# GpSimd rotation-table builder: renormalisation and the per-sequence sample slots at the end of `table(i)`

A Trainium2 kernel in raw Bass, reviewed for correctness before it was run.

## The reference

~~~python
import math, functools
import jax, jax.numpy as jnp
from jax import lax
import numpy as np
D_MODEL = 2048
BATCH = 1
SEQ = 256
DEPTH = 1
DEC_BATCH = 8
DEC_SEQ = 8
PAST_LEN = 2048
PAGE_SIZE = 128
MIX = D_MODEL
HEAD_DIM = 64
ATT_WIDTH = MIX // 2
N_HEADS = ATT_WIDTH // HEAD_DIM
SSM_WIDTH = MIX // 4
SSM_GROUP = 16
N_SSM_GROUPS = SSM_WIDTH // SSM_GROUP
SSM_STATE = 64
CONV_CH = MIX // 4
CONV_K = 3
ATT_PATTERNS = ((128, 1), (512, 4), (2048, 16))
ATT_SPAN = 128
ATT_BLOCK = 128
ATT_MAX_WINDOW = 2048
D_FF = -(-8 * D_MODEL // (3 * 256)) * 256
IN_COLS = 3 * ATT_WIDTH + SSM_WIDTH + 3 * CONV_CH
SPLITS = (ATT_WIDTH, 2 * ATT_WIDTH, 3 * ATT_WIDTH, 3 * ATT_WIDTH + SSM_WIDTH,
          3 * ATT_WIDTH + SSM_WIDTH + CONV_CH, 3 * ATT_WIDTH + SSM_WIDTH + 2 * CONV_CH)
DT_MIN = 0.001
DT_MAX = 0.1
RMS_EPS = 1e-6
NEG = -1e30
kernel_name = 'hymba_s5_shortconv_dilated_swa_step'
def rmsnorm(x, g):
    xf = x.astype(jnp.float32)
    y = xf * lax.rsqrt(jnp.mean(xf * xf, axis=-1, keepdims=True) + RMS_EPS)
    return (y * g.astype(jnp.float32)).astype(x.dtype)
def to_streams(t, d):
    b, s = t.shape[:2]
    t = t.reshape((b, s // d, d) + t.shape[2:])
    t = jnp.moveaxis(t, 2, 1)
    return t.reshape((b * d, s // d) + t.shape[3:])
def from_streams(t, b, d):
    n, l = t.shape[:2]
    t = t.reshape((b, d, l) + t.shape[2:])
    t = jnp.moveaxis(t, 1, 2)
    return t.reshape((b, l * d) + t.shape[3:])
def band_attention(q, k, v):
    n, l = q.shape[:2]
    nb = -(-l // ATT_BLOCK)
    lp = nb * ATT_BLOCK
    pad = ((0, 0), (0, lp - l), (0, 0), (0, 0))
    q, k, v = [jnp.pad(t, pad).reshape(n, nb, ATT_BLOCK, N_HEADS, HEAD_DIM) for t in (q, k, v)]
    def with_prev(t):
        prev = jnp.pad(t[:, :-1], ((0, 0), (1, 0), (0, 0), (0, 0), (0, 0)))
        return jnp.concatenate([prev, t], axis=2)
    kb, vb = with_prev(k), with_prev(v)
    s = jnp.einsum('nbqhd,nbkhd->nbhqk', q, kb) * (HEAD_DIM ** -0.5)
    qi = jnp.arange(ATT_BLOCK)[:, None]
    kj = jnp.arange(2 * ATT_BLOCK)[None, :]
    dist = qi + ATT_BLOCK - kj
    blk = jnp.arange(nb)[:, None, None]
    valid = (dist >= 0) & (dist <= ATT_SPAN) & ((blk > 0) | (kj >= ATT_BLOCK))
    s = jnp.where(valid[None, :, None], s, NEG)
    lse = jax.nn.logsumexp(s, axis=-1)
    p = jnp.exp(s - lse[..., None])
    o = jnp.einsum('nbhqk,nbkhd->nbqhd', p, vb).reshape(n, lp, N_HEADS, HEAD_DIM)[:, :l]
    lse = jnp.moveaxis(lse, 2, 3).reshape(n, lp, N_HEADS)[:, :l]
    return o, lse
def combine_branches(outs, lses):
    w = jax.nn.softmax(jnp.stack(lses, axis=0), axis=0)
    return jnp.einsum('pbsh,pbshd->bshd', w, jnp.stack(outs, axis=0))
def dilated_attention_prompt(q, k, v):
    b = q.shape[0]
    outs, lses = [], []
    for _, d in ATT_PATTERNS:
        o, lse = band_attention(to_streams(q, d), to_streams(k, d), to_streams(v, d))
        outs.append(from_streams(o, b, d))
        lses.append(from_streams(lse, b, d))
    return combine_branches(outs, lses)
def dilated_attention_sample(q, k, v, kv_buf):
    t = q.shape[1]
    w_buf = kv_buf.shape[1]
    k_all = jnp.concatenate([kv_buf[:, :, 0].astype(jnp.float32), k], axis=1)
    v_all = jnp.concatenate([kv_buf[:, :, 1].astype(jnp.float32), v], axis=1)
    steps = jnp.arange(ATT_SPAN + 1)
    outs, lses = [], []
    for _, d in ATT_PATTERNS:
        idx = w_buf + jnp.arange(t)[:, None] - steps[None, :] * d
        valid = idx >= 0
        idx = jnp.maximum(idx, 0)
        kg = k_all[:, idx]
        vg = v_all[:, idx]
        s = jnp.einsum('bthd,btkhd->bthk', q, kg) * (HEAD_DIM ** -0.5)
        s = jnp.where(valid[None, :, None, :], s, NEG)
        lse = jax.nn.logsumexp(s, axis=-1)
        p = jnp.exp(s - lse[..., None])
        outs.append(jnp.einsum('bthk,btkhd->bthd', p, vg))
        lses.append(lse)
    return combine_branches(outs, lses)
def ssm_mixer(u, p, h0):
    f32 = jnp.float32
    bt, l, _ = u.shape
    uf = u.astype(f32).reshape(bt, l, N_SSM_GROUPS, SSM_GROUP)
    a_re = p['ssm_a_re'].astype(f32)
    a_im = p['ssm_a_im'].astype(f32)
    dt = jnp.exp(p['ssm_log_dt'].astype(f32))[:, None]
    mag = jnp.exp(a_re * dt)
    ang = a_im * dt
    ab_re, ab_im = mag * jnp.cos(ang), mag * jnp.sin(ang)
    den = a_re * a_re + a_im * a_im
    nr, ni = ab_re - 1.0, ab_im
    cf_re = (nr * a_re + ni * a_im) / den
    cf_im = (ni * a_re - nr * a_im) / den
    b_re, b_im = p['ssm_b_re'].astype(f32), p['ssm_b_im'].astype(f32)
    bb_re = cf_re[..., None] * b_re - cf_im[..., None] * b_im
    bb_im = cf_re[..., None] * b_im + cf_im[..., None] * b_re
    x_re = jnp.einsum('blgc,gnc->blgn', uf, bb_re)
    x_im = jnp.einsum('blgc,gnc->blgn', uf, bb_im)
    a_re_b = jnp.broadcast_to(ab_re, x_re.shape)
    a_im_b = jnp.broadcast_to(ab_im, x_re.shape)
    def comb(e1, e2):
        ar1, ai1, br1, bi1 = e1
        ar2, ai2, br2, bi2 = e2
        return (ar2 * ar1 - ai2 * ai1, ar2 * ai1 + ai2 * ar1,
                ar2 * br1 - ai2 * bi1 + br2, ar2 * bi1 + ai2 * br1 + bi2)
    pr, pi, h_re, h_im = lax.associative_scan(comb, (a_re_b, a_im_b, x_re, x_im), axis=1)
    if h0 is not None:
        s_re = h0[0].astype(f32)[:, None]
        s_im = h0[1].astype(f32)[:, None]
        h_re, h_im = h_re + pr * s_re - pi * s_im, h_im + pr * s_im + pi * s_re
    c_re, c_im = p['ssm_c_re'].astype(f32), p['ssm_c_im'].astype(f32)
    y = (jnp.einsum('blgn,gcn->blgc', h_re, c_re) - jnp.einsum('blgn,gcn->blgc', h_im, c_im)
         + p['ssm_d'].astype(f32) * uf)
    y = jax.nn.gelu(y.reshape(bt, l, SSM_WIDTH))
    y = y * jax.nn.sigmoid(y @ p['ssm_w_glu'].astype(f32) + p['ssm_b_glu'].astype(f32))
    return y.astype(u.dtype), h_re[:, -1], h_im[:, -1]
def conv_mixer(h, gb, gc, w_conv, buf):
    u = gc * h
    l = u.shape[1]
    if buf is None:
        prefix = jnp.zeros((u.shape[0], CONV_K - 1, u.shape[2]), u.dtype)
    else:
        prefix = buf.astype(u.dtype)
    up = jnp.concatenate([prefix, u], axis=1)
    y = sum(w_conv[j] * up[:, j:j + l] for j in range(CONV_K))
    return gb * y, up[:, -(CONV_K - 1):]
def trunk_layer(x, p, attend, conv_buf, ssm_h0):
    bt, l, _ = x.shape
    xn = rmsnorm(x, p['g_mix_norm'])
    z = xn @ p['w_in']
    q, k, v, u, h, gb, gc = jnp.split(z, SPLITS, axis=-1)
    heads = lambda t: t.reshape(bt, l, N_HEADS, HEAD_DIM).astype(jnp.float32)
    q, k, v = heads(q), heads(k), heads(v)
    o_att = attend(q, k, v).reshape(bt, l, ATT_WIDTH).astype(x.dtype)
    y_ssm, h_re, h_im = ssm_mixer(u, p, ssm_h0)
    y_conv, conv_state = conv_mixer(h, gb, gc, p['conv_w'], conv_buf)
    g = p['g_out']
    mixed = jnp.concatenate([
        rmsnorm(o_att, g[:ATT_WIDTH]),
        rmsnorm(y_ssm.astype(x.dtype), g[ATT_WIDTH:ATT_WIDTH + SSM_WIDTH]),
        rmsnorm(y_conv.astype(x.dtype), g[ATT_WIDTH + SSM_WIDTH:])], axis=-1)
    x = x + mixed @ p['w_out']
    xn = rmsnorm(x, p['g_ffn_norm'])
    x = x + (jax.nn.silu(xn @ p['w_gate']) * (xn @ p['w_up'])) @ p['w_down']
    return x, k, v, conv_state, h_re, h_im
def setup_inputs(seed: int = 0) -> dict:
    key = jax.random.key(seed)
    ks = jax.random.split(key, 26)
    f32 = jnp.float32
    nrm = lambda k, shape, scale: scale * jax.random.normal(k, shape, f32)
    gain = lambda k, shape: 1.0 + 0.02 * jax.random.normal(k, shape, f32)
    kv_buf = min(ATT_MAX_WINDOW, PAST_LEN)
    sshape = (DEPTH, N_SSM_GROUPS, SSM_STATE)
    a_im_init = jnp.pi * jnp.arange(SSM_STATE, dtype=f32)
    return {
        'x_prompt': nrm(ks[0], (BATCH, SEQ, D_MODEL), 1.0),
        'x_sample': nrm(ks[1], (DEC_BATCH, DEC_SEQ, D_MODEL), 1.0),
        'cache_kv': nrm(ks[2], (DEPTH, DEC_BATCH, kv_buf, 2, N_HEADS, HEAD_DIM), 1.0),
        'state_conv': nrm(ks[3], (DEPTH, DEC_BATCH, CONV_K - 1, CONV_CH), 1.0),
        'state_ssm_re': nrm(ks[4], (DEPTH, DEC_BATCH, N_SSM_GROUPS, SSM_STATE), 0.5),
        'state_ssm_im': nrm(ks[5], (DEPTH, DEC_BATCH, N_SSM_GROUPS, SSM_STATE), 0.5),
        'g_mix_norm': gain(ks[6], (DEPTH, D_MODEL)),
        'w_in': nrm(ks[7], (DEPTH, D_MODEL, IN_COLS), D_MODEL ** -0.5),
        'ssm_a_re': -0.5 + nrm(ks[8], sshape, 0.01),
        'ssm_a_im': a_im_init + nrm(ks[9], sshape, 0.01),
        'ssm_log_dt': jax.random.uniform(ks[10], (DEPTH, N_SSM_GROUPS), f32, math.log(DT_MIN), math.log(DT_MAX)),
        'ssm_b_re': nrm(ks[11], (DEPTH, N_SSM_GROUPS, SSM_STATE, SSM_GROUP), (2 * SSM_GROUP) ** -0.5),
        'ssm_b_im': nrm(ks[12], (DEPTH, N_SSM_GROUPS, SSM_STATE, SSM_GROUP), (2 * SSM_GROUP) ** -0.5),
        'ssm_c_re': nrm(ks[13], (DEPTH, N_SSM_GROUPS, SSM_GROUP, SSM_STATE), (2 * SSM_STATE) ** -0.5),
        'ssm_c_im': nrm(ks[14], (DEPTH, N_SSM_GROUPS, SSM_GROUP, SSM_STATE), (2 * SSM_STATE) ** -0.5),
        'ssm_d': nrm(ks[15], (DEPTH, N_SSM_GROUPS, SSM_GROUP), 1.0),
        'ssm_w_glu': nrm(ks[16], (DEPTH, SSM_WIDTH, SSM_WIDTH), SSM_WIDTH ** -0.5),
        'ssm_b_glu': nrm(ks[17], (DEPTH, SSM_WIDTH), 0.01),
        'conv_w': nrm(ks[18], (DEPTH, CONV_K, CONV_CH), CONV_K ** -0.5),
        'g_out': gain(ks[19], (DEPTH, MIX)),
        'w_out': nrm(ks[20], (DEPTH, MIX, D_MODEL), MIX ** -0.5),
        'g_ffn_norm': gain(ks[21], (DEPTH, D_MODEL)),
        'w_gate': nrm(ks[22], (DEPTH, D_MODEL, D_FF), D_MODEL ** -0.5),
        'w_up': nrm(ks[23], (DEPTH, D_MODEL, D_FF), D_MODEL ** -0.5),
        'w_down': nrm(ks[24], (DEPTH, D_FF, D_MODEL), D_FF ** -0.5),
        'g_final': gain(ks[25], (D_MODEL,)),
    }
def reference(x_prompt, x_sample, cache_kv, state_conv, state_ssm_re, state_ssm_im,
              g_mix_norm, w_in, ssm_a_re, ssm_a_im, ssm_log_dt, ssm_b_re, ssm_b_im,
              ssm_c_re, ssm_c_im, ssm_d, ssm_w_glu, ssm_b_glu, conv_w, g_out, w_out,
              g_ffn_norm, w_gate, w_up, w_down, g_final):
    n_keep = min(ATT_MAX_WINDOW, x_prompt.shape[1])
    xp, xs = x_prompt, x_sample
    kv_p, conv_p, sre_p, sim_p = [], [], [], []
    kv_s, conv_s, sre_s, sim_s = [], [], [], []
    for i in range(DEPTH):
        p = {'g_mix_norm': g_mix_norm[i], 'w_in': w_in[i], 'ssm_a_re': ssm_a_re[i],
             'ssm_a_im': ssm_a_im[i], 'ssm_log_dt': ssm_log_dt[i], 'ssm_b_re': ssm_b_re[i],
             'ssm_b_im': ssm_b_im[i], 'ssm_c_re': ssm_c_re[i], 'ssm_c_im': ssm_c_im[i],
             'ssm_d': ssm_d[i], 'ssm_w_glu': ssm_w_glu[i], 'ssm_b_glu': ssm_b_glu[i],
             'conv_w': conv_w[i], 'g_out': g_out[i], 'w_out': w_out[i],
             'g_ffn_norm': g_ffn_norm[i], 'w_gate': w_gate[i], 'w_up': w_up[i], 'w_down': w_down[i]}
        xp, k, v, c_state, h_re, h_im = trunk_layer(xp, p, dilated_attention_prompt, None, None)
        kv_p.append(jnp.stack([k[:, -n_keep:], v[:, -n_keep:]], axis=2).astype(x_prompt.dtype))
        conv_p.append(c_state)
        sre_p.append(h_re)
        sim_p.append(h_im)
        attend = functools.partial(dilated_attention_sample, kv_buf=cache_kv[i])
        xs, k, v, c_state, h_re, h_im = trunk_layer(xs, p, attend, state_conv[i],
                                                    (state_ssm_re[i], state_ssm_im[i]))
        kv_s.append(jnp.stack([k, v], axis=2).astype(cache_kv.dtype))
        conv_s.append(c_state)
        sre_s.append(h_re)
        sim_s.append(h_im)
    y_prompt = rmsnorm(xp, g_final)
    y_sample = rmsnorm(xs, g_final)
    return (y_prompt, y_sample,
            jnp.stack(kv_p), jnp.stack(conv_p), jnp.stack(sre_p), jnp.stack(sim_p),
            jnp.stack(kv_s), jnp.stack(conv_s), jnp.stack(sre_s), jnp.stack(sim_s))
_drawn_inputs = setup_inputs
def setup_inputs(seed=0):
    import zlib
    import numpy as np
    out = dict(_drawn_inputs(seed))
    spreads = {}
    factors = {'ssm_a_re': 13.363,
     'ssm_b_glu': 21.388,
     'g_out': 3.851,
     'g_ffn_norm': 4.931,
     'g_final': 7.387}
    for name, (base, spread) in spreads.items():
        noise = np.random.default_rng([zlib.crc32(name.encode()), seed]).standard_normal(out[name].shape)
        drawn = base * np.exp(spread * noise) if base else spread * noise
        out[name] = __import__('jax').numpy.asarray(drawn.astype(out[name].dtype))
    for name, factor in factors.items():
        out[name] = (out[name] * factor).astype(out[name].dtype)
    return out
~~~

## The kernel before

This version passed the check below.

Parts that the change does not touch are left out, as marked.

~~~python
import math
from contextlib import ExitStack
import concourse.bass as bass
import numpy as np
from concourse import mybir
ALU = mybir.AluOpType
ACT = mybir.ActivationFunctionType
AX = mybir.AxisListType
F32 = mybir.dt.float32
F32R = mybir.dt.float32r
I32 = mybir.dt.int32
ds = bass.ds
P = 128
D_MODEL, SEQ, DEC_BATCH, DEC_SEQ, PAST_LEN = 2048, 256, 8, 8, 2048
NT = SEQ + DEC_BATCH * DEC_SEQ
KT = D_MODEL // P
N_HEADS, HEAD_DIM = 16, 64
ATT_WIDTH = N_HEADS * HEAD_DIM
SSM_WIDTH = CONV_CH = 512
SSM_GROUP, SSM_STATE = 16, 64
N_GROUPS = SSM_WIDTH // SSM_GROUP
ST = N_GROUPS * SSM_STATE // P
D_FF = 5632
FT = D_FF // P
IN_COLS = 5120
ZT = IN_COLS // P
EPS = 1e-6
NEG = -1e30
SCALE = HEAD_DIM ** -0.5
PATTERNS = ((128, 1), (512, 4), (2048, 16))
ZQ, ZK, ZV, ZU, ZH, ZGB, ZGC = 0, 8, 16, 24, 28, 32, 36
NF = 8
NC = 4
SL = SEQ + DEC_BATCH * (DEC_SEQ + 1)
STEP1 = DEC_SEQ + 1
CL = (SEQ + 2) + DEC_BATCH * (DEC_SEQ + 2)
KEYS_OLD = 768
KEY_TILES = (KEYS_OLD + 512) // P
NKEYS = KEY_TILES * P + DEC_BATCH * DEC_SEQ
UNIT = 1024
RAW, SPL = 4, 2
U_IN, U_DOWN = D_MODEL // 256, D_FF // 256
N_IN = IN_COLS // 512 * U_IN
N_OUT = D_MODEL // 512 * U_IN
N_GU = 2 * D_FF // 512 * U_IN
N_DN = D_MODEL // 512 * U_DOWN
# ... lines 47 to 53 left out
def constants():
    t = np.arange(P) % DEC_SEQ
    past = log_mask(multiplicity(PAST_LEN + t[:, None] - cache_positions()[None, :]))
    new = np.full((P, 2 * DEC_BATCH - 1, DEC_SEQ), NEG, np.float32)
    new[:, DEC_BATCH - 1] = log_mask(multiplicity(t[:, None] - np.arange(DEC_SEQ)[None, :]))
    q = np.arange(P)[:, None]
    first = log_mask(multiplicity(q - np.arange(P)[None, :]))
# ... lines 61 to 65 left out
C_ID, C_PAST = 0, P
C_NEW = C_PAST + KEY_TILES * P
C_PROMPT = C_NEW + (2 * DEC_BATCH - 1) * DEC_SEQ
C_KEEP = C_PROMPT + 3 * P
C_END = C_KEEP + SL
V_MIX, V_OUT, V_FFN, V_FIN, V_D, V_GLU, V_CW = 0, 16, 32, 48, 64, 68, 72
V_ARE, V_AIM, V_DT = 84, 100, 116
V_END = 132
# ... lines 74 to 89 left out
def build(nc, a, o):
    with ExitStack() as ctx:
# ... lines 92 to 106 left out
        END = H0 + 112640
        ZEND = H0 + ZT * NT * 4
# ... lines 109 to 115 left out
        var = keep.take("var", [P, NT])
        halo = keep.take("halo", [P, NC, 2 * DEC_BATCH])
        x1 = at("x1", [P, KT, NT], F32, X0)
        xh = at("xh", [P, KT, NT], F32R, XN0)
# ... lines 120 to 136 left out
        ptk = deadv.take("ptk", [P, KEY_TILES + 1, P])
        qbd = deadv.take("qbd", [P, DEC_BATCH, NF, 2 * DEC_SEQ])
        deadg = Region(H0 + ZGB * NT * 4, ZEND)
        sp = deadg.take("sp", [P, 2, 3 * P])
# ... lines 141 to 150 left out
        cmat = low.take("cmat", [P, 2, ST, 32])
        h0 = low.take("h0", [P, 2, ST, DEC_BATCH])
        ho = low.take("ho", [P, 2, ST, STEP1])
        par = low.take("par", [P, 30, ST])
# ... lines 155 to 179 left out
        ps = ctx.enter_context(nc.psum_tensor("ps", [P, 8, 512], F32))
# ... lines 181 to 190 left out
        S = {n: ctx.enter_context(nc.semaphore(n)) for n in names}
        RAW_IN = [S[f"raw_in{i}"] for i in range(RAW)]
        K_IN = [S[f"k_in{i}"] for i in range(4)]
        V_IN = [S[f"v_in{i}"] for i in range(KEY_TILES)]
        FREE = [S["free0"], S["free1"]]
        GEMMS = {"in": (a["w_in"], 0, IN_COLS // 1024, U_IN, 0),
# ... lines 197 to 199 left out
        PAIRS = 20
        NORMS = [(0, KT, V_MIX), (0, 8, V_OUT), (8, 4, V_OUT + 8), (12, 4, V_OUT + 12), (0, KT, V_FFN), (0, KT, V_FIN)]
# ... lines 202 to 222 left out
        def _(sy):
# ... lines 224 to 259 left out
            for c in range(NC):
                sy.dma_start(o["conv"][:, c, 2:18].rearrange("p (b j) -> p b j", j=2),
                             cu[:, c, SEQ + 2:CL].rearrange("p (b s) -> p b s", s=DEC_SEQ + 2)[:, :, DEC_SEQ:]) \
                    .then_inc(S["conv_stored"], 16)
            def cache(it, last):
                n = it * (2 * KEY_TILES)
                for r in range(2):
                    for j in range(KEY_TILES * r + 4, KEY_TILES * (r + 1) + (0 if last and r else 4)):
                        load_k(n, j)
                    if not (last and r):
                        for j in range(KEY_TILES * (r + 1), KEY_TILES * (r + 2)):
                            load_v(n, j)
# ... lines 272 to 289 left out
        def _(act):
# ... lines 291 to 334 left out
            with act.Fori(0, NC) as it:
                for r in range(2):
# ... lines 337 to 345 left out
                    act.wait_ge(S["s_max"], it * 2 + (r + 1))
                    act.activation(sall[:, r], sall[:, r], ACT.Exp, bias=smax[:, 1, r:r + 1], scale=SCALE,
                                   accum_out=smax[:, 2, r:r + 1]).then_inc(S["p_exp"], 1)
                    for e in range(2):
                        for t in range(2):
                            act.wait_ge(S["ps_max"], it * 4 + (2 * r + e + 1))
                            lo, hi = (0, P) if t == 0 else (P, 3 * P)
                            act.activation(sp[:, e, lo:hi], sp[:, e, lo:hi], ACT.Exp, bias=pmax[:, 1, 2 * e + t:2 * e + t + 1],
                                           scale=SCALE, accum_out=pmax[:, 2, 2 * e + t:2 * e + t + 1]).then_inc(S["pp_exp"], 1)
                    for g in range(3):
                        act.wait_ge(S["pt_done"], it * 6 + (3 * r + g + 1))
# ... lines 357 to 416 left out
        def _(dve):
# ... lines 418 to 457 left out
            def arr(i):
                return par[:, i, :]
            def round_to(out, x, scale):
                step(v.tensor_scalar(out, x, scale, 12582912.0, ALU.mult, ALU.add))
                step(v.tensor_scalar(out, out, -12582912.0, None, ALU.add))
            def exp(out, x, k, r):
# ... lines 464 to 476 left out
            DT, MAG, ANG = 0, 1, 2
# ... lines 478 to 492 left out
            SIN, COS = 14, 15
# ... lines 494 to 515 left out
            def cf(i):
                return par[:, i, :].rearrange("p (s a) -> p s a", a=1).to_broadcast([P, ST, 32])
            step(v.tensor_tensor(btmp[:, 0], bmat[:, 0], cf(9), ALU.mult))
            step(v.tensor_tensor(btmp[:, 1], bmat[:, 1], cf(10), ALU.mult))
# ... lines 520 to 526 left out
            dve.wait_ge(S["const_in"], 48)
            sam = cu[:, :, SEQ + 2:CL].rearrange("p c (b s) -> p c b s", s=DEC_SEQ + 2)
            zs = lambda t: z[:, t:t + NC, SEQ:NT].rearrange("p c (b s) -> p c b s", s=DEC_SEQ)
            step(v.memset(cu[:, :, 0:2], 0.0), wait=False)
            step(v.tensor_tensor(cu[:, :, 2:SEQ + 2], z[:, ZGC:ZGC + NC, 0:SEQ], z[:, ZH:ZH + NC, 0:SEQ], ALU.mult), wait=False)
# ... lines 532 to 535 left out
            for c in range(NC):
                cw = lambda j: vec[:, V_CW + 4 * j + c:V_CW + 4 * j + c + 1]
                step(v.tensor_scalar(ca[:, c, 0:n], cu[:, c, 0:n], cw(0), None, ALU.mult))
                for j in (1, 2):
                    step(v.scalar_tensor_tensor(out=ca[:, c, 0:n], in0=cu[:, c, j:n + j], scalar=cw(j), in1=ca[:, c, 0:n],
                                                op0=ALU.mult, op1=ALU.add))
            cas = ca[:, :, SEQ + 2:CL].rearrange("p c (b s) -> p c b s", s=DEC_SEQ + 2)
            step(v.tensor_tensor(z[:, ZH:ZH + NC, 0:SEQ], z[:, ZGB:ZGB + NC, 0:SEQ], ca[:, :, 0:SEQ], ALU.mult), wait=False)
            for c in range(NC):
                last = v.tensor_tensor(zs(ZH)[:, c], zs(ZGB)[:, c], cas[:, c, :, 0:DEC_SEQ], ALU.mult)
                if c < NC - 1:
                    step(last)
            last.then_inc(S["conv_done"], 1)
            dve.wait_ge(S["bt_done"], 2)
            for i in range(2):
                v.tensor_copy(bt[:, i].rearrange("p c n -> p (c n)"), ps[:, 6 + i, :]).then_inc(S["bt_moved"], 1)
            dve.wait_ge(S["conv_stored"], 16 * (1 + NC))
            with dve.Fori(0, NC) as it:
                step = Steps(dve, S["dve_step"])
                step.enter(it, 75)
                def scan(i):
                    b = i % 2
                    c_, s_ = tabc[:, b, :], tabs[:, b, :]
                    dve.wait_ge(S["tab_ready"], it * 4 + (i + 1))
                    dve.wait_ge(S["x_proj"], it * 4 + (i + 1))
                    xre, xim = ps[:, 6, 0:SL], ps[:, 7, 0:SL]
                    step(v.tensor_tensor(tm[:, 0], xre, c_, ALU.mult), wait=False)
                    step(v.tensor_tensor(tm[:, 1], xim, s_, ALU.mult), wait=False)
                    step(v.tensor_tensor(tm[:, 2], xim, c_, ALU.mult))
                    v.tensor_tensor(tm[:, 3], xre, s_, ALU.mult).then_inc(S["x_rot"], 1)
                    step(v.tensor_tensor(xr[:, 0], tm[:, 0], tm[:, 1], ALU.add))
                    dve.wait_ge(S["x_rot"], it * 4 + (i + 1))
# ... lines 568 to 570 left out
                    for a_ in range(2):
                        step(v.tensor_tensor_scan(gr[:, a_, :], dec[:, b, :], xr[:, a_, :], 0.0, ALU.mult, ALU.add), wait=a_ == 1)
                    step(v.tensor_tensor(tm[:, 0], gr[:, 0], c_, ALU.mult), wait=False)
                    step(v.tensor_tensor(tm[:, 1], gr[:, 1], s_, ALU.mult), wait=False)
                    step(v.tensor_tensor(tm[:, 2], gr[:, 0], s_, ALU.mult), wait=False)
                    step(v.tensor_tensor(tm[:, 3], gr[:, 1], c_, ALU.mult))
                    dve.wait_ge(S["c_done"], it * 4 + max(i - 1, 0))
                    step(v.tensor_tensor(hb[:, b, 0], tm[:, 0], tm[:, 1], ALU.subtract))
# ... lines 579 to 582 left out
                for r in range(2):
                    dve.wait_ge(S["pt_done"], it * 6)
                    for g in range(3):
# ... lines 586 to 589 left out
                        v.tensor_tensor(sall[:, r, 512 * g:512 * g + w], ps[:, b, 0:w], const[:, c0:c0 + w], ALU.add) \
                            .then_inc(S["s_masked"], 1)
                    new = C_NEW - P + 8 * (DEC_BATCH - 1 - r)
                    v.tensor_tensor(sall[:, r, KEY_TILES * P:NKEYS], ps[:, b, 256:320], const[:, ds(it * -16 + new, 64)], ALU.add) \
                        .then_inc(S["s_masked"], 1)
                    dve.wait_ge(S["s_masked"], it * 8 + (4 * r + 4))
                    step(v.tensor_reduce(smax[:, 0, r:r + 1], sall[:, r], AX.X, ALU.max))
                    v.tensor_scalar(smax[:, 1, r:r + 1], smax[:, 0, r:r + 1], -SCALE, None, ALU.mult).then_inc(S["s_max"], 1)
                    for e in range(2):
                        dve.wait_ge(S["ps_done"], it * 4 + (2 * r + e + 1))
                        if e == 0:
                            dve.wait_ge(S["ppt_done"], it * 4 + 2 * r)
                        v.tensor_tensor(sp[:, e], ps[:, score_bank("p", r, e), 0:3 * P], const[:, C_PROMPT - P:C_PROMPT + 2 * P], ALU.add) \
                            .then_inc(S["ps_masked"], 1)
                        dve.wait_ge(S["ps_masked"], it * 4 + (2 * r + e + 1))
                        step(v.tensor_reduce(pmax[:, 0, 2 * e:2 * e + 1], sp[:, e, 0:P], AX.X, ALU.max), wait=False)
                        step(v.tensor_reduce(pmax[:, 0, 2 * e + 1:2 * e + 2], sp[:, e, P:3 * P], AX.X, ALU.max))
                        v.tensor_scalar(pmax[:, 1, 2 * e:2 * e + 2], pmax[:, 0, 2 * e:2 * e + 2], -SCALE, None, ALU.mult) \
                            .then_inc(S["ps_max"], 1)
                    dve.wait_ge(S["p_exp"], it * 2 + (r + 1))
                    step(v.reciprocal(smax[:, 3, r:r + 1], smax[:, 2, r:r + 1]))
                    v.tensor_scalar(sall[:, r], sall[:, r], smax[:, 3, r:r + 1], None, ALU.mult).then_inc(S["p_norm"], 1)
                    dve.wait_ge(S["pp_exp"], it * 8 + (4 * r + 4))
                    step(v.reciprocal(pmax[:, 3, :], pmax[:, 2, :]))
                    for e in range(2):
                        step(v.tensor_scalar(sp[:, e, 0:P], sp[:, e, 0:P], pmax[:, 3, 2 * e:2 * e + 1], None, ALU.mult), wait=False)
                        v.tensor_scalar(sp[:, e, P:3 * P], sp[:, e, P:3 * P], pmax[:, 3, 2 * e + 1:2 * e + 2], None, ALU.mult) \
                            .then_inc(S["pp_norm"], 1)
                    scan(2 * r)
                    dve.wait_ge(S["o_done"], it * 2 + (r + 1))
                    for e in range(2):
                        src = ps[64 * e:64 * e + 64, 4, 0:P].rearrange("p (f n) -> p f n", f=NF)[:, :, 8 * e:8 * e + 8]
                        v.tensor_copy(z[64 * e:64 * e + 64, 0:NF, ds(it * 16 + (SEQ + 8 * r), 8)], src).then_inc(S["o_moved"], 1)
                    scan(2 * r + 1)
                dve.wait_ge(S["c_done"], it * 4 + 4)
                yb = z[:, ds(it + ZU, 1), :].rearrange("p a n -> p (a n)")
                step(v.scalar_tensor_tensor(out=yb[:, 0:SEQ], in0=us[:, 0:SEQ], scalar=dcol[:], in1=ps[:, 5, 0:SEQ],
                                            op0=ALU.mult, op1=ALU.add), wait=False)
                tail = lambda x: x.rearrange("p (b s) -> p b s", s=STEP1)[:, :, 1:]
                v.scalar_tensor_tensor(out=yb[:, SEQ:NT].rearrange("p (b s) -> p b s", s=DEC_SEQ), in0=tail(us[:, SEQ:SL]),
                                       scalar=dcol[:], in1=tail(ps[:, 5, SEQ:SL]), op0=ALU.mult, op1=ALU.add).then_inc(S["y_acc"], 1)
                step.leave(NC)
            for c in range(NC):
                dve.wait_ge(S["glu_sig"], c + 1)
                if c == 0:
                    dve.wait_ge(S["glu_done"], NC)
                if c == NC - 1:
                    dve.wait_ge(S["glu_in"], 32)
                    dve.wait_ge(S["po_moved"], 2 * NC)
                v.tensor_tensor(z[:, ZU + c, :], z[:, ZU + c, :], ysig[:, c, :], ALU.mult) \
                    .then_inc(S["y_step"] if c < NC - 1 else S["mixed_done"], 1)
            dve.wait_ge(S["y_step"], NC - 1)
            dve.wait_ge(S["mixed_done"], 1)
            for k in (1, 2, 3):
                norm(k)
            def x_out(which, it, g):
                _, first, _, units, _ = GEMMS[which]
                dve.wait_ge(S["unit_done"], it * (2 * units) + (SPL + first + units * (g + 1)))
                t = x1[:, ds(it * 8 + 4 * g, 4), :]
                v.tensor_tensor(t, ps[:, 4 * g:4 * g + 4, 0:NT], t, ALU.add).then_inc(FREE[g], 1)
            def x_pair(which, it, first):
                units = GEMMS[which][3]
                for j in range(2 * units):
                    split(which, it, j)
                    if j == 1 and not first:
                        x_out(which, it - 1, 1)
                    if j == units + 1:
                        x_out(which, it, 0)
            x_pair("out", 0, True)
            x_pair("out", 1, False)
            x_out("out", 1, 1)
            for g in range(2):
                dve.wait_ge(FREE[g], 1 + 7)
            norm(4)
            def gate(it):
                dve.wait_ge(FREE[0], it + (1 + 7 + 1))
                dve.wait_ge(S["unit_done"], it * (2 * U_IN) + (SPL + N_IN + N_OUT + 2 * U_IN))
                t = hm[:, ds(it * 4, 4), :]
                v.tensor_tensor(t, ps[:, 4:8, 0:NT], t, ALU.mult).then_inc(FREE[1], 1)
            def h_low(it):
                dve.wait_ge(S["h_hi"], it + 1)
                v.tensor_tensor(hl[:, ds(it * 4, 4), :], hm[:, ds(it * 4, 4), :], hh[:, ds(it * 4, 4), :].bitcast(F32), ALU.subtract) \
                    .then_inc(S["h_lo"], 1)
            def gu_pair(it, first):
                for j in range(2 * U_IN):
                    split("gu", it, j)
                    if j == 1 and not first:
                        gate(it - 1)
                    if j == 5 and not first:
                        h_low(it - 1)
            gu_pair(0, True)
            with dve.Fori(1, D_FF // 512) as it:
                gu_pair(it, False)
            gate(D_FF // 512 - 1)
            h_low(D_FF // 512 - 1)
            x_pair("dn", 0, True)
            x_pair("dn", 1, False)
            x_out("dn", 1, 1)
            for g in range(2):
                dve.wait_ge(FREE[g], 1 + PAIRS)
            norm(5)
        @block.gpsimd
        def _(pool):
            g_ = nc.gpsimd
            step = Steps(pool, S["pool_step"])
            pool.wait_ge(S["vp_moved"], 6)
            pool.wait_ge(S["kv_stored"], 16)
            step(g_.memset(qbd[:], 0.0))
            for e in range(2):
                for b in range(DEC_BATCH):
                    g_.tensor_copy(qbd[64 * e:64 * e + 64, b, :, 8 * e:8 * e + 8],
                                   z[64 * e:64 * e + 64, ZQ:ZQ + NF, SEQ + 8 * b:SEQ + 8 * b + 8]).then_inc(S["qbd_ready"], 1)
                pool.wait_ge(S["qbd_ready"], DEC_BATCH * (e + 1))
            step(g_.memset(us[:], 0.0))
            pool.wait_ge(S["bt_moved"], 2)
            pool.wait_ge(S["conv_stored"], 16 * (1 + NC))
            before = step.done
            with pool.Fori(0, NC) as it:
                step = Steps(pool, S["pool_step"])
                step.done = before
                step.enter(it, 252)
                def apart():
                    pool.wait_ge(S["kv_stored"], 16)
                def heads(r):
                    pool.wait_ge(S["po_done"], it * 4 + 2 * r)
                    apart()
                    for dst, t in ((qs, ZQ), (ks, ZK)):
                        step(g_.tensor_copy(dst[:].rearrange("p (a n) -> p a n", a=1), z[:, ds(it * 2 + (t + r), 1), 0:SEQ]), wait=False)
                    g_.tensor_copy(vs[:], vp[:, :, ds(it * (2 * P) + r * P, P)]).then_inc(S["q_static"], 1)
                def table(i):
                    b = i % 2
                    pool.wait_ge(S["ssm_h"], it * 4 + max(i - 1, 0))
                    apart()
                    c_, s_ = tabc[:, b, :], tabs[:, b, :]
                    column = lambda k: par[:, k, ds(it * 4 + i, 1)]
                    step(g_.tensor_copy(c_[:, 0:1], column(15)), wait=False)
                    step(g_.tensor_copy(s_[:, 0:1], column(14)), wait=False)
                    step(g_.tensor_copy(magc[:], column(1)))
                    k = 1
                    while k < SEQ:
                        ck_, sk_ = (x[:, k - 1:k].to_broadcast([P, k]) for x in (c_, s_))
                        step(g_.tensor_tensor(ptmp[:, 0, 0:k], c_[:, 0:k], ck_, ALU.mult), wait=False)
                        step(g_.tensor_tensor(ptmp[:, 1, 0:k], s_[:, 0:k], sk_, ALU.mult), wait=False)
                        step(g_.tensor_tensor(ptmp[:, 2, 0:k], c_[:, 0:k], sk_, ALU.mult), wait=False)
                        step(g_.tensor_tensor(ptmp[:, 3, 0:k], s_[:, 0:k], ck_, ALU.mult))
                        step(g_.tensor_tensor(c_[:, k:2 * k], ptmp[:, 0, 0:k], ptmp[:, 1, 0:k], ALU.subtract), wait=False)
                        step(g_.tensor_tensor(s_[:, k:2 * k], ptmp[:, 2, 0:k], ptmp[:, 3, 0:k], ALU.add))
                        k *= 2
                    q0, q1 = (ptmp[:, 2 * j:2 * j + 2, :].rearrange("p a n -> p (a n)") for j in range(2))
                    step(g_.tensor_tensor(q0, c_[:, 0:SEQ], c_[:, 0:SEQ], ALU.mult), wait=False)
                    step(g_.tensor_tensor(q1, s_[:, 0:SEQ], s_[:, 0:SEQ], ALU.mult))
                    step(g_.tensor_tensor(q0, q0, q1, ALU.add))
                    step(g_.tensor_tensor(dec[:, b, :], const[:, C_KEEP - P:C_END - P], magc[:].to_broadcast([P, SL]), ALU.mult), wait=False)
                    step(g_.tensor_scalar(q0, q0, -0.5, 1.5, ALU.mult, ALU.add))
                    step(g_.tensor_tensor(c_[:, 0:SEQ], c_[:, 0:SEQ], q0, ALU.mult), wait=False)
                    step(g_.tensor_tensor(s_[:, 0:SEQ], s_[:, 0:SEQ], q0, ALU.mult))
                    apart()
                    for x, one in ((c_, 1.0), (s_, 0.0)):
                        slots = x[:, SEQ:SL].rearrange("p (b s) -> p b s", s=STEP1)
                        first = x[:, 0:DEC_SEQ].rearrange("p (a s) -> p a s", a=1).to_broadcast([P, DEC_BATCH, DEC_SEQ])
                        step(g_.tensor_copy(slots[:, :, 1:], first), wait=False)
                        last = g_.memset(slots[:, :, 0:1], one)
                        if one:
                            step(last, wait=False)
                    last.then_inc(S["tab_ready"], 1)
                pool.wait_ge(S["y_acc"], it)
                apart()
                ub = z[:, ds(it + ZU, 1), :].rearrange("p a n -> p (a n)")
                step(g_.tensor_copy(us[:, 0:SEQ], ub[:, 0:SEQ]), wait=False)
                step(g_.tensor_copy(us[:, SEQ:SL].rearrange("p (b s) -> p b s", s=STEP1)[:, :, 1:],
                                    ub[:, SEQ:NT].rearrange("p (b s) -> p b s", s=DEC_SEQ)), wait=False)
                step(g_.tensor_copy(bs[:].rearrange("p a (c n) -> p a c n", c=1), bt[:, :, ds(it, 1), :]), wait=False)
                step(g_.tensor_copy(dcol[:], vec[:, ds(it + V_D, 1)]), wait=False)
                g_.tensor_copy(cs[:], cmat[:, :, ds(it * 4, 4), :]).then_inc(S["ssm_static"], 1)
                heads(0)
                table(0)
                table(1)
                heads(1)
                table(2)
                table(3)
                step.leave(NC)
        @block.tensor
        def _(pe):
            t_ = nc.tensor
            pe.sem_inc(S["unit_done"], SPL)
            pe.sem_inc(S["free0"], 1)
            pe.sem_inc(S["free1"], 1)
            pe.sem_inc(S["k_used"], 4)
            pe.sem_inc(S["v_used"], KEY_TILES)
            def sum_squares(k):
                for c in range(NORMS[k][1] // 4):
                    q = tiles_before(k) // 4 + c
                    pe.wait_ge(S["sq_ready"], q + 1)
                    for i in range(4):
                        t_.matmul(ps[:, 7, 0:NT], ones[:], sq[:, q % 2, i, :], start=(c == 0 and i == 0),
                                  stop=(4 * c + i == NORMS[k][1] - 1)).then_inc(S["sq_used"], 1)
            def product(which, ah, al, ready):
                _, first, pairs, units, before = GEMMS[which]
                with pe.Fori(0, pairs) as it:
                    for g in range(2):
                        pe.wait_ge(FREE[g], it + (before + 1))
                        for j in range(units):
                            pe.wait_ge(S["w_lo"], it * (2 * units) + (RAW + first + g * units + j + 1))
                            slot = (g * units + j) % SPL
                            for kk in range(2):
                                k = 2 * j + kk
                                if ready and g == 0:
                                    ready(k)
                                for n in range(4):
                                    out = ps[:, 4 * g + n, 0:NT]
                                    w = slice(512 * kk + P * n, 512 * kk + P * n + P)
                                    t_.matmul(out, whi[:, slot, w], ah[:, k, :], start=(k == 0), stop=False)
                                    t_.matmul(out, whi[:, slot, w], al[:, k, :], start=False, stop=False)
                                    last = t_.matmul(out, wlo[:, slot, w], ah[:, k, :], start=False, stop=(k == 2 * units - 1))
                            last.then_inc(S["unit_done"], 1)
            pe.wait_ge(S["ones_set"], 1)
            sum_squares(0)
            product("in", xh, xl, lambda k: pe.wait_ge(S["m_lo"], k + 1))
            for g in range(2):
                pe.wait_ge(FREE[g], 1 + IN_COLS // 1024)
            pe.wait_ge(S["const_in"], 48)
            for c in range(6):
                cols = slice(P * (c // 2), P * (c // 2) + P) if c < 4 else slice(SEQ, NT)
                for i in range(4):
                    f = 4 * (c % 2) + i
                    last = t_.transpose(ps[0:(P if c < 4 else 64), c, P * i:P * i + P], z[:, ZV + f, cols], ident[:])
                last.then_inc(S["vpt_done"], 1)
            pe.wait_ge(S["bt_ready"], 2)
            for i in range(2):
                for c in range(NC):
                    last = t_.transpose(ps[:, 6 + i, P * c:P * c + P], bmat[:, i, 4 * c:4 * c + 4, :].rearrange("p s n -> p (s n)"), ident[:])
                last.then_inc(S["bt_done"], 1)
            pe.wait_ge(S["bt_moved"], 2)
            pe.wait_ge(S["vp_moved"], 6)
            pe.wait_ge(S["qbd_ready"], 2 * DEC_BATCH)
            with pe.Fori(0, NC) as it:
                def score_free(key):
                    n = score_turn[key] - 2
                    if n < 0:
                        pe.wait_ge(S["ps_masked"], it * 4)
                        return
                    kind, r, g = next(k for k, m in score_turn.items() if m == n)
                    if kind == "s":
                        pe.wait_ge(S["sk_moved"], it * 8 + (4 * r + (g + 1 if g < 2 else 4)))
                    else:
                        pe.wait_ge(S["ps_masked"], it * 4 + (2 * r + g + 1))
                def turn_free(key):
                    n = turn[key] - 2
                    if n < 0:
                        pe.wait_ge(S["ppt_moved"], it * 4)
                        return
                    kind, r, g = next(k for k, m in turn.items() if m == n)
                    if kind == "sq":
                        pe.wait_ge(S["s_masked"], it * 8 + (4 * r + (g + 1 if g < 2 else 4)))
                    elif kind == "pt":
                        pe.wait_ge(S["pt_moved"], it * 8 + (4 * r + (g + 1 if g < 2 else 4)))
                    else:
                        pe.wait_ge(S["ppt_moved"], it * 4 + (2 * r + g + 1))
                def scores(r, g):
                    score_free(("s", r, g))
                    b = score_bank("s", r, g)
                    q = lambda f: qbd[:, ds(it * 2 + r, 1), f, :].rearrange("p a n -> p (a n)")
                    for j in range(4 * g, min(4 * g + 4, KEY_TILES)):
                        n = KEY_TILES * r + j
                        pe.wait_ge(K_IN[n % 4], it * (16 * 2 * KEY_TILES // 4) + 16 * (n // 4 + 1))
                        for f in range(NF):
                            col = P * (j - 4 * g) + 16 * f
                            last = t_.matmul(ps[:, b, col:col + 16], kt[:, n % 4, P * f:P * f + P], q(f), start=True, stop=True)
                        last.then_inc(S["k_used"], 1)
                        if j == KEY_TILES - 2:
                            for f in range(NF):
                                t_.matmul(ps[0:64, b, 256 + 16 * f:272 + 16 * f], z[:, ZK + f, SEQ:NT], q(f), start=True, stop=True)
                def turn_scores(r, g):
                    turn_free(("sq", r, g))
                    b, k = turn_bank("sq", r, g), (3 * r + g) % 2
                    pe.wait_ge(S["sk_moved"], it * 8 + (4 * r + (g + 1 if g < 2 else 4)))
                    for i in range(4 if g < 2 else 2):
                        last = t_.transpose(ps[:, b, P * i:P * i + P], sk[:, k, P * i:P * i + P], ident[:])
                    if g == 2:
                        last = t_.transpose(ps[:, b, 256:320], sk[0:64, k, 256:384], ident[0:64, 0:64])
                    last.then_inc(S["sq_done"], 1)
                def prompt_scores(r):
                    pe.wait_ge(S["q_static"], it * 2 + (r + 1))
                    for e in range(2):
                        score_free(("p", r, e))
                        b, h = score_bank("p", r, e), slice(64 * e, 64 * e + 64)
                        t_.matmul(ps[:, b, 0:P], qs[h, 0:P], ks[h, 0:P], start=True, stop=True)
                        t_.matmul(ps[:, b, P:3 * P], qs[h, P:2 * P], ks[h, :], start=True, stop=True).then_inc(S["ps_done"], 1)
                def probabilities(r):
                    pe.wait_ge(S["p_norm"], it * 2 + (r + 1))
                    for g in range(3):
                        turn_free(("pt", r, g))
                        b = turn_bank("pt", r, g)
                        for i in range(4 if g < 2 else 2):
                            n = 4 * g + i
                            last = t_.transpose(ps[:, b, P * i:P * i + P], sall[:, r, P * n:P * n + P], ident[:])
                        if g == 2:
                            last = t_.transpose(ps[0:64, b, 256:384], sall[:, r, KEY_TILES * P:NKEYS], ident[:])
                        last.then_inc(S["pt_done"], 1)
                    pe.wait_ge(S["po_moved"], it * 2 + r)
                    for j in range(KEY_TILES + 1):
                        pe.wait_ge(S["pt_moved"], it * 8 + (4 * r + (j // 4 + 1 if j < KEY_TILES else 4)))
                        if j < KEY_TILES:
                            pe.wait_ge(V_IN[j], it * 32 + 16 * (r + 1))
                        for f in range(NF):
                            w = slice(P * f, P * f + P)
                            lhs, rhs = (vt[:, j, w], ptk[:, j, 16 * f:16 * f + 16]) if j < KEY_TILES else \
                                (vn[0:64, w], ptk[0:64, j, 16 * f:16 * f + 16])
                            last = t_.matmul(ps[:, 4, 16 * f:16 * f + 16], lhs, rhs, start=(j == 0 and f == 0),
                                             stop=(j == KEY_TILES), skip_group_check=True)
                        last.then_inc(S["v_used"] if j < KEY_TILES else S["o_done"], 1)
                def prompt_probabilities(r):
                    for e in range(2):
                        pe.wait_ge(S["pp_norm"], it * 4 + (2 * r + e + 1))
                        turn_free(("pp", r, e))
                        b = turn_bank("pp", r, e)
                        for i in range(3):
                            last = t_.transpose(ps[:, b, P * i:P * i + P], sp[:, e, P * i:P * i + P], ident[:])
                        last.then_inc(S["ppt_done"], 1)
                        if e == 0:
                            pe.wait_ge(S["o_moved"], it * 4 + (2 * r + 2))
# ... lines 911 to 948 left out
            for n in range(NC):
                for k in range(NC):
                    last = t_.matmul(ps[:, n, 0:NT], wglu[:, k, P * n:P * n + P], z[:, ZU + k, :], start=(k == 0), stop=(k == NC - 1))
                last.then_inc(S["glu_done"], 1)
            for k in (1, 2, 3):
                if k > 1:
# ... lines 955 to 973 left out
def kernel(x_prompt, x_sample, cache_kv, state_conv, state_ssm_re, state_ssm_im, g_mix_norm, w_in, ssm_a_re, ssm_a_im,
# ... lines 975 to 982 left out
    kv = arr(cache_kv)[0]
    ck = kv[:, pos, 0].reshape(DEC_BATCH, KEY_TILES, P, NF, P)
    ins["ck"] = ck.transpose(0, 1, 4, 3, 2).reshape(-1, P, NF * P)
    ins["cv"] = kv[:, pos, 1].reshape(-1, P, ATT_WIDTH)
# ... lines 987 to 996 left out
    ins["halo"] = features(arr(state_conv)[0].reshape(-1, CONV_CH))
    ins["state"] = np.stack([arr(x)[0].reshape(DEC_BATCH, ST, P).transpose(2, 1, 0) for x in (state_ssm_re, state_ssm_im)], axis=1)
    def blocks(x):
        x = x.reshape(ST, 2, SSM_STATE, SSM_GROUP)
# ... lines 1001 to 1006 left out
    ins["consts"] = constants()
    outs = {"y": (P, KT, NT), "kv": (P, 2 * NF, NT), "conv": (P, NC, 2 + 2 * DEC_BATCH), "state": (P, 2, ST, STEP1)}
    nc = bacc.Bacc("TRN2", target_bir_lowering=False, num_devices=1)
    arrays, a, o = {}, {}, {}
    for name, x in ins.items():
        x = np.ascontiguousarray(x)
        arrays[f"in_{name}"] = x
        a[name] = nc.dram_tensor(f"in_{name}", x.shape, mybir.dt.from_np(x.dtype), kind="ExternalInput").ap()
    for name, shape in outs.items():
        o[name] = nc.dram_tensor(f"out_{name}", shape, F32, kind="ExternalOutput").ap()
# ... lines 1017 to 1024 left out
    c = np.ascontiguousarray
    return (c(y[:SEQ][None]), c(y[SEQ:].reshape(DEC_BATCH, DEC_SEQ, D_MODEL)),
            c(kvt[:SEQ][None, None]), c(conv[:2][None, None]), c(st[0, 0][None, None]), c(st[1, 0][None, None]),
            c(kvt[SEQ:].reshape(1, DEC_BATCH, DEC_SEQ, 2, N_HEADS, HEAD_DIM)),
            c(conv[2:].reshape(1, DEC_BATCH, 2, CONV_CH)), c(st[0, 1:][None]), c(st[1, 1:][None]))
~~~

## The change

`table(i)` builds cosine and sine tables by doubling, then multiplies them by a correction `q0` that pulls each pair back to unit length. The sample slots, eight copies of the first eight corrected entries each preceded by 1 or 0, used to be copied after that correction had landed, which cost a wait. The new version forms the slots directly as `first * scale` from the uncorrected table and `q0`, and corrects the main 256 columns last. All six closing instructions can then issue back to back, and the last one signals `tab_ready`.

~~~diff
--- before.py
+++ after.py
@@ -740,18 +740,16 @@
                     step(g_.tensor_tensor(q1, s_[:, 0:SEQ], s_[:, 0:SEQ], ALU.mult))
                     step(g_.tensor_tensor(q0, q0, q1, ALU.add))
                     step(g_.tensor_tensor(dec[:, b, :], const[:, C_KEEP - P:C_END - P], magc[:].to_broadcast([P, SL]), ALU.mult), wait=False)
                     step(g_.tensor_scalar(q0, q0, -0.5, 1.5, ALU.mult, ALU.add))
-                    step(g_.tensor_tensor(c_[:, 0:SEQ], c_[:, 0:SEQ], q0, ALU.mult), wait=False)
-                    step(g_.tensor_tensor(s_[:, 0:SEQ], s_[:, 0:SEQ], q0, ALU.mult))
-                    apart()
                     for x, one in ((c_, 1.0), (s_, 0.0)):
                         slots = x[:, SEQ:SL].rearrange("p (b s) -> p b s", s=STEP1)
-                        first = x[:, 0:DEC_SEQ].rearrange("p (a s) -> p a s", a=1).to_broadcast([P, DEC_BATCH, DEC_SEQ])
-                        step(g_.tensor_copy(slots[:, :, 1:], first), wait=False)
-                        last = g_.memset(slots[:, :, 0:1], one)
-                        if one:
-                            step(last, wait=False)
+                        first, scale = (y[:, 0:DEC_SEQ].rearrange("p (a s) -> p a s", a=1).to_broadcast([P, DEC_BATCH, DEC_SEQ])
+                                        for y in (x, q0))
+                        step(g_.tensor_tensor(slots[:, :, 1:], first, scale, ALU.mult), wait=False)
+                        step(g_.memset(slots[:, :, 0:1], one), wait=False)
+                    step(g_.tensor_tensor(c_[:, 0:SEQ], c_[:, 0:SEQ], q0, ALU.mult), wait=False)
+                    last = g_.tensor_tensor(s_[:, 0:SEQ], s_[:, 0:SEQ], q0, ALU.mult)
                     last.then_inc(S["tab_ready"], 1)
                 pool.wait_ge(S["y_acc"], it)
                 apart()
                 ub = z[:, ds(it + ZU, 1), :].rearrange("p a n -> p (a n)")
~~~

## The check

The check is the build for the chip, then a run in the instruction-level simulator with its race detector on. The run must end, and the outputs must be finite and agree with the reference within bounds. The ways it can end:

A. it passes
B. a data race: two accesses to the same memory (SBUF, PSUM or DRAM) that nothing orders, a PSUM bank conflict among them
C. a semaphore race: a wait that different increments can meet, or an increment or clear that is not ordered with a wait and can change what the wait sees
D. deadlock or hang: instructions wait on each other for ever, whether the build finds the cycle, the simulator stops, or the run times out
E. NaN or inf turns up in an output or on the way
F. wrong values: finite, but they differ from the reference by more than the check allows
G. a read of memory that was never written or still holds another tile's data, or an access out of bounds
H. the build refuses the kernel: no space, an operand or instruction that the hardware rules do not allow, or a check of the builder such as low-precision accumulation
I. the chip stops the program with an error

## The review, before the run

**Same-engine overwrite inside the tail (least trusted).** The slot product reads `x[:, 0:DEC_SEQ]` under `wait=False`. The later `c_[:, 0:SEQ] * q0` overwrites those eight columns in place with no wait between. `s_` has the same pattern.
- This is write-after-read only: nothing in the tail reads a value that another tail instruction writes.
- Both instructions cover the same partitions. By the Trainium skill's GPSIMD Engine Reference, each core serves its own sixteen partitions and starts instruction N+1 after its share of N. A later write therefore cannot overtake the earlier read.
- Three instructions separate the pair on `c_`, and two separate it on `s_`.
- A detector that demands a semaphore even for this order would report it. No visible line of the old code has an unwaited pair of this kind to settle the question.

**Reads at the head of the tail.** `step(g_.tensor_scalar(q0, q0, -0.5, 1.5, ...))` still waits. Its count includes the earlier `dec` step and the last doubling step. `q0`, `c_[0:256]` and `s_[0:256]` have therefore landed before the first slot product.

**`q0` against the next table.** `q0` is `ptmp[:, 0:2]`, and its last reader is now `last`, which has no `pool_step` increment and no wait.
- The next writer is `ptmp[:, 0, 0:k]` in the next `table`.
- Before it stands `step(g_.tensor_copy(magc[:], column(1)))`, which waits for an instruction issued after `last`.
- In-order completion on this engine closes the gap. The passing version already relies on it: the tensor engine reads `qs` and `ks` after waiting only for `q_static` on the later `vs` copy.

**`tab_ready`.** It moves from the sine memset to the sine multiply, which is now the last instruction. The slot products, both memsets and the cosine multiply all precede it in the queue. There is still one increment per table, four per trip, against `it * 4 + (i + 1)` on the vector engine.

**Step count.** `enter(it, 252)` must still hold.
- Old table: 3 + 8·6 + 2 + 1 + 1 + 1 + 2 + 3 = 61.
- New table: 3 + 48 + 2 + 1 + 1 + 1 for the front, 4 for the slots, 1 for cosine, again 61.
- 4·61 + 4 (`us` twice, `bs`, `dcol`) + 4 (two `heads`) = 252.

The sine multiply lost its step and the sine memset gained one, so every later threshold is unchanged.

**Reuse of `tabc`, `tabs` and `dec`.** `wait_ge(S["ssm_h"], it * 4 + max(i - 1, 0))` is untouched. Table 2 waits for scan 0 and table 3 for scan 1. Tables 0 and 1 wait for all scans of the previous trip. The two-buffer rotation stays safe.

**Slot columns.** The product writes offsets 1 to 8 of each nine-column slot and the memset writes offset 0. They are disjoint, start at column 256, and do not touch the main columns. Together they fill 8·9 = 72 columns, so nothing is left unwritten.

**Shapes.** `first`, `scale` and the destination are all [128, 8, 8]. `q0[:, 0:8]` is a contiguous slice of the flattened `ptmp`. Partition plus two free dimensions fits a two-input instruction, and broadcast inputs already occur in this builder.

**Removed `apart()`.** That wait is on `kv_stored >= 16`, which was met before the loop, so it orders no data. Here it stood in front of a `tensor_copy`. The new first instruction is a `tensor_tensor`, and such instructions already follow step waits directly, for example after the `magc` copy.

**Numerics.** Each slot element is the same product of the same two fp32 values as before. Only the place of the multiply changed, so the values should be identical.

**Deadlock.** No new cross-engine wait appears, and one same-engine wait is gone.

Chances: A 0.68, B 0.22, C 0.02, D 0.01, E 0.01, F 0.02, G 0.01, H 0.02, I 0.01.

Forecast: A.

## The result

The version failed with a data race.

~~~text
RaceCondition: Single-core race (core 0)
WRITE(tabc_96) without proper synchronization with prior op READ(tabc_96) which is Pool instruction #88, but this WRITE is only synchronized with Pool instructions through #87.
Prior Instruction I-4012 :  PL TensorTensor wait:S[pool_step]>=R[Pool_tmp_4009] out=[dt.float32@tabc_96_set+257:[[656, 128], [9, 8], [1, 8]]] in=[dt.float32@tabc_96_set:[[656, 128], [0, 8], [1, 8]], dt.float32@ptmp_103_set:[[512, 128], [0, 8], [1, 8]]] op=AluOpType.mult  update:S[pool_step]++1
Current Instruction I-4016 :  PL TensorTensor out=[dt.float32@tabc_96_set:[[656, 128], [1, 256]]] in=[dt.float32@tabc_96_set:[[656, 128], [1, 256]], dt.float32@ptmp_103_set:[[512, 128], [1, 256]]] op=AluOpType.mult  update:S[pool_step]++1
~~~

## The repair

A later version passed the same check. Against the failing version:

~~~diff
--- before.py
+++ after.py
@@ -740,19 +740,19 @@
                     step(g_.tensor_tensor(q1, s_[:, 0:SEQ], s_[:, 0:SEQ], ALU.mult))
                     step(g_.tensor_tensor(q0, q0, q1, ALU.add))
                     step(g_.tensor_tensor(dec[:, b, :], const[:, C_KEEP - P:C_END - P], magc[:].to_broadcast([P, SL]), ALU.mult), wait=False)
                     step(g_.tensor_scalar(q0, q0, -0.5, 1.5, ALU.mult, ALU.add))
                     for x, one in ((c_, 1.0), (s_, 0.0)):
                         slots = x[:, SEQ:SL].rearrange("p (b s) -> p b s", s=STEP1)
                         first, scale = (y[:, 0:DEC_SEQ].rearrange("p (a s) -> p a s", a=1).to_broadcast([P, DEC_BATCH, DEC_SEQ])
                                         for y in (x, q0))
                         step(g_.tensor_tensor(slots[:, :, 1:], first, scale, ALU.mult), wait=False)
-                        step(g_.memset(slots[:, :, 0:1], one), wait=False)
+                        step(g_.memset(slots[:, :, 0:1], one), wait=one == 0.0)
                     step(g_.tensor_tensor(c_[:, 0:SEQ], c_[:, 0:SEQ], q0, ALU.mult), wait=False)
                     last = g_.tensor_tensor(s_[:, 0:SEQ], s_[:, 0:SEQ], q0, ALU.mult)
                     last.then_inc(S["tab_ready"], 1)
                 pool.wait_ge(S["y_acc"], it)
                 apart()
                 ub = z[:, ds(it + ZU, 1), :].rearrange("p a n -> p (a n)")
                 step(g_.tensor_copy(us[:, 0:SEQ], ub[:, 0:SEQ]), wait=False)
                 step(g_.tensor_copy(us[:, SEQ:SL].rearrange("p (b s) -> p b s", s=STEP1)[:, :, 1:],
                                     ub[:, SEQ:NT].rearrange("p (b s) -> p b s", s=DEC_SEQ)), wait=False)
~~~

## Why

**The fault.** Two unwaited steps in the new tail touch the same eight columns. The slot product reads them:

`step(g_.tensor_tensor(slots[:, :, 1:], first, scale, ALU.mult), wait=False)`

Here `first` is `x[:, 0:DEC_SEQ]`. On the first pass of the loop `x` is `c_`. After the loop, the main correction writes those columns in place:

`step(g_.tensor_tensor(c_[:, 0:SEQ], c_[:, 0:SEQ], q0, ALU.mult), wait=False)`

Every step between the two carries `wait=False`. Nothing makes Pool see the read complete before the write issues.

**How the message follows.** The first five of the tail's six instructions are, in order: cosine slot product, cosine memset, sine slot product, sine memset, cosine multiply. I-4012 to I-4016 is the same run of five.
- I-4012 is the slot product. Its output starts at `+257`, which is `SEQ + 1`, and its first input starts at column 0 with steps `[0, 8], [1, 8]`.
- I-4012 carries the `pool_step` wait. That wait belongs to the step before it, the `tensor_scalar` on `q0`, which was called without `wait=False`.
- I-4016 is the cosine multiply, which writes `[1, 256]` from column 0. It carries no wait.

The read is Pool instruction #88, and the write is ordered only "through #87". The last wait therefore covers what came before the slot product, but not the slot product itself. Here the detector does not take Pool's issue order as an ordering of this read before this write.

The old tail had no such pair. Its copy read `x[:, 0:DEC_SEQ]` after both corrections had landed behind a waited step, and nothing in that tail wrote those columns afterwards.

The sine pair has the same shape: the slot product reads `s_[:, 0:8]`, and `last` writes `s_[:, 0:SEQ]`, again with no wait between. The run stopped at the cosine pair, so a report on the sine pair is inferred.

**The repair.** One line changes: the memset takes `wait=one == 0.0`. That is false on the cosine pass (`one` is 1.0) and true on the sine pass (0.0). Pool then waits on `pool_step` after the sine memset, before either main multiply.

By that point both slot products have issued and counted a step. One wait therefore orders both reads before both overwrites. This adds a real semaphore order; it does not hide the report. The wait adds no increment, since `step.enter(it, 252)` stays and the repaired version passes.

No other line of the repair differs. The repaired version still signals `tab_ready` from `last`, still gives `last` no `pool_step` increment, and still lacks the second `apart()`. None of these caused the failure.

**Not settled.** `tabc_96_set` without a buffer offset means `b` is 0, so the table is `i` 0 or 2. The index is not printed, but two tables of 62 instructions each come before table 2 in a trip, so the ordinal #88 fits table 0. The trip is not printed. The body of the `Steps` helper is left out above; its waiting behaviour is read from its calls and from the printed `wait:` field.

## On a chip

Probably only the checker objects. The Trainium skill's GPSIMD Engine Reference says each Pool core serves its own sixteen partitions and starts the next instruction after finishing its share of the last, and both accesses start at partition 0 over 128 partitions, so the same core reads and later overwrites each column. That page's measured hazard is a read of partitions written by a different core; no chip run of this unwaited overwrite is shown.

## The review in hindsight

The review named the right pair as least trusted, counted the instructions between correctly, and gave B 0.22, but it forecast A. Its sentence "A later write therefore cannot overtake the earlier read." argues about the engine, and nothing shown contradicts it there, but the check includes a race detector. The review did say that a detector "that demands a semaphore even for this order would report it"; what went wrong is that it gave this too little weight.

The review also said "No visible line of the old code has an unwaited pair of this kind to settle the question", and still forecast A. The visible waits leaned the other way. In the Pool prologue, `step(g_.memset(qbd[:], 0.0))` waits although the next Pool instructions only overwrite parts of `qbd` and read none of it. That is a same-engine ordering with no data read, and the passing code still pays for a wait.

Its precedent for in-order completion, `qs` and `ks` behind `q_static`, was used for the `q0` reuse and is sound there: a waiter waits on a later instruction of the engine. It does not bear on the reported pair, whose overwrite waits on nothing at or after the read. The counts of steps, `tab_ready` and the `q0` reuse held up, since the repaired version passes with all of them unchanged.

## What to carry to other kernels

When a value is now computed from the uncorrected data and an in-place correction moves later, list every read of the old data and find the wait between it and the overwrite. In this run the detector demanded a semaphore wait that covers the read, although both instructions sit on GpSimd and cover the same partitions. Here one wait placed after the last read ordered both reads before both overwrites. Elsewhere, check what each increment covers: a later DMA's completion, or an increment on a sequencer-only instruction, does not show that its engine's earlier compute has finished, unless that engine has waited for it or drained.
